# A change to a kernel

A Trainium2 kernel in Tile. Each change is traced through the code before it is run; then its result is given, and at the end why.

## The inputs

From the reference program:

~~~python
D_MODEL = 1024
BATCH = 1
SEQ = 2048
DEPTH = 1
DEC_BATCH = 1
DEC_SEQ = 256
PAST_LEN = 128
HEAD_DIM = 64
M_HEADS = 8
M_WIDTH = M_HEADS * HEAD_DIM
A_HEADS = 8
A_KV_HEADS = 2
A_WIDTH = A_HEADS * HEAD_DIM
KV_WIDTH = A_KV_HEADS * HEAD_DIM
MIX_WIDTH = M_WIDTH + A_WIDTH
N_GATES = 4 * M_HEADS
IN_COLS = 4 * M_WIDTH + N_GATES + A_WIDTH + 2 * KV_WIDTH
D_FF = 2816
CONV_W = 3
GRID_W = 64
CHUNK = 64
Q_BLOCK = 128
ROPE_THETA = 10000.0
EPS = 1e-6
kernel_name = "hybrid_mlstm_gqa_convffn_encoder"
_drawn_inputs = setup_inputs
def setup_inputs(seed: int = 0) -> dict:
    key = jax.random.key(seed)
    ks = jax.random.split(key, 20)
    nrm = jax.random.normal
    f32 = jnp.float32
    forget_bias = jnp.tile(jnp.linspace(3.0, 6.0, M_HEADS, dtype=f32), 2)
    b_gates = jnp.concatenate([
        0.1 * nrm(ks[0], (DEPTH, 2 * M_HEADS), f32),
        forget_bias[None] + 0.1 * nrm(ks[1], (DEPTH, 2 * M_HEADS), f32),
    ], axis=-1)
    conv_center = jnp.array([0.0, 1.0, 0.0], f32).reshape(1, 3, 1)
    return {
        "x_prompt": nrm(ks[2], (BATCH, SEQ, D_MODEL), f32),
        "x_sample": nrm(ks[3], (DEC_BATCH, DEC_SEQ, D_MODEL), f32),
        "w_in": nrm(ks[4], (DEPTH, D_MODEL, IN_COLS), f32) * D_MODEL ** -0.5,
        "b_gates": b_gates,
        "mh_norm_w": 1.0 + 0.05 * nrm(ks[5], (DEPTH, M_WIDTH), f32),
        "q_norm_w": 1.0 + 0.05 * nrm(ks[6], (DEPTH, HEAD_DIM), f32),
        "k_norm_w": 1.0 + 0.05 * nrm(ks[7], (DEPTH, HEAD_DIM), f32),
        "w_out": nrm(ks[8], (DEPTH, MIX_WIDTH, D_MODEL), f32) * MIX_WIDTH ** -0.5,
        "norm1_w": 1.0 + 0.05 * nrm(ks[9], (DEPTH, D_MODEL), f32),
        "norm2_w": 1.0 + 0.05 * nrm(ks[10], (DEPTH, D_MODEL), f32),
        "w_up": nrm(ks[11], (DEPTH, D_MODEL, 2 * D_FF), f32) * D_MODEL ** -0.5,
        "conv_w": conv_center + 0.3 * nrm(ks[12], (DEPTH, CONV_W, 2 * D_FF), f32),
        "conv_b": 0.01 * nrm(ks[13], (DEPTH, 2 * D_FF), f32),
        "w_down": nrm(ks[14], (DEPTH, D_FF, D_MODEL), f32) * D_FF ** -0.5,
        "final_norm_w": 1.0 + 0.05 * nrm(ks[15], (D_MODEL,), f32),
    }
def setup_inputs(seed=0):
    import zlib
    import numpy as np
    out = dict(_drawn_inputs(seed))
    spreads = {}
    factors = {'q_norm_w': 8.0, 'k_norm_w': 8.0, 'conv_b': 7.639, 'mh_norm_w': 3.215}
    for name, (base, spread) in spreads.items():
        noise = np.random.default_rng([zlib.crc32(name.encode()), seed]).standard_normal(out[name].shape)
        drawn = base * np.exp(spread * noise) if base else spread * noise
        out[name] = __import__('jax').numpy.asarray(drawn.astype(out[name].dtype))
    for name, factor in factors.items():
        out[name] = (out[name] * factor).astype(out[name].dtype)
    return out
~~~

## The kernel

This version passes the check below. Parts that the changes do not touch are left out, as marked.

~~~python
from contextlib import ExitStack, nullcontext
import numpy as np
import concourse.bass as bass
import concourse.tile as tile
from concourse import mybir
from concourse.masks import make_identity
F32 = mybir.dt.float32
F32R = mybir.dt.float32r
AF = mybir.ActivationFunctionType
ALU = mybir.AluOpType
AX = mybir.AxisListType
PSUM = bass.MemoryType.PSUM
# ... lines 13 to 18 left out
NT = T // P
NT1 = T1 // P
HD = 64
# ... lines 22 to 32 left out
BT = 256
NB = T // BT
# ... lines 35 to 42 left out
NH = 580
NW = 2 * NH + 1
DT = (0, 2 * NH, T)
HB = BLK // 2
# ... lines 47 to 90 left out
def queue_behind(tc, later, *earlier):
    for e in earlier:
        tc.add_manual_dep(later.ins, e.ins.name,
                          mybir.DependencyInfo(mybir.DependencyClass.NoSync, mybir.DependencyReason.DATA), reason="queue")
# ... lines 95 to 111 left out
        r = pool.tile([P, step], F32, tag="raw", name=f"{name}_{k}", bufs=bufs)
        split(g, hi[:, k:k + step], lo[:, k:k + step], src[:, k:k + step], r, col)
def rstd_cols(g, sp, pp, sqs, n, ptag, name, bufs=1):
# ... lines 115 to 118 left out
    for t in range(k):
        for i, sq in enumerate(sqs):
            g.rs.append(nc.tensor.matmul(ps[:, 504 + 2 * t:506 + 2 * t], sq[:, t * P:(t + 1) * P], g.ones, start=i == 0,
# ... lines 122 to 133 left out
def rstd_bc(g, sp, pp, sqs, n, ptag, name, bufs=1):
    return rstd_rows(g, *rstd_cols(g, sp, pp, sqs, n, ptag, name, bufs), n)
def phase_a(g, tc, sw, st_x, after_x, after_mm, after_pj, wm):
    nc = g.nc
    with ExitStack() as st:
        sp = st.enter_context(tc.tile_pool(name="a_s", bufs=2, reuse_waits="tile"))
        cp = st.enter_context(tc.tile_pool(name="a_c", bufs=1, reuse_waits="tile"))
        pp = st.enter_context(tc.tile_pool(name="a_p", bufs=2, space=PSUM, reuse_waits="tile"))
# ... lines 142 to 217 left out
        def post_a(i, pj):
# ... lines 219 to 230 left out
            xq = sp.tile([P, 10, HD], F32, tag="t2", name=f"qkq{i}", bufs=2)
# ... lines 232 to 235 left out
        def post_b(i, qk, r):
# ... lines 237 to 240 left out
            t2 = sp.tile([P, 10, HD], F32, tag="t2", name=f"t2_{i}", bufs=2)
            def half(t, z):
                return t.rearrange("p h (r z f) -> p h r z f", r=2, z=2)[:, :, :, z, :]
            for a, (h0, h1) in enumerate(((0, 8), (8, 10))):
# ... lines 245 to 247 left out
                for q in range(2):
                    sin = tab[:, ti, a, 1:2, :].rearrange("p h (r z f) -> p h r z f", r=2, z=2)[:, :, :, q, :]
                    nc.vector.tensor_tensor(half(t2[:, h0:h1, :], q), half(xh[:, h0:h1, :], 1 - q),
                                            sin.to_broadcast([P, n, 2, 16]), ALU.mult)
            nc.vector.tensor_tensor(t1, t1, t2, ALU.add)
# ... lines 253 to 347 left out
def gate_math(g, tc):
# ... lines 349 to 356 left out
    with ExitStack() as st:
        sp = st.enter_context(tc.tile_pool(name="g_s", bufs=1, side="right", reuse_waits="tile"))
        pp = st.enter_context(tc.tile_pool(name="g_p", bufs=1, space=PSUM, side="right", reuse_waits="tile"))
# ... lines 360 to 393 left out
        for d in range(2):
            pe.append(pp.tile([P, 2, NT, 8], F32, tag="pb" if d else "pt", name=f"pe{d}"))
# ... lines 396 to 433 left out
def attention(g, tc, s1, s2, pp):
# ... lines 435 to 447 left out
    def load_kv(grp, k0, k1, after=None):
# ... lines 449 to 453 left out
        for t0 in range(0, n, 4):
# ... lines 455 to 471 left out
            parts.append((kk, kl1, vs))
    class HB:
        pass
    def part(s):
        t, r = 0, []
        for q in s.qs:
            r.append((t, q))
# ... lines 479 to 529 left out
    def scores(s, kp):
        N = s.N
        parts = []
        for z in range(2):
# ... lines 534 to 543 left out
            parts.append((ph, pl))
# ... lines 545 to 596 left out
    for n in range(len(hbs)):
# ... lines 598 to 601 left out
        for kp in range(nkp):
            todo.append((cur, kp, scores(cur, kp)))
# ... lines 604 to 639 left out
def mlstm(g, tc, s1, sp, sw, sn, pj_, pm):
# ... lines 641 to 647 left out
    def weights(p):
# ... lines 649 to 656 left out
        for i in range(NT):
            s.C.append(sp.tile([P, 2, 65], F32, tag="C", name=f"C{p}_{i}", bufs=NT))
        for b in range(NB):
            s.kT.append(s1.tile([P, BT], F32, tag="kT", name=f"mkT{p}_{b}", bufs=NB))
            s.qb.append(s1.tile([P, 2, 2, P], F32, tag="qb", name=f"qb{p}_{b}", bufs=NB))
            s.va.append(s1.tile([P, 2, 2, 65], F32, tag="va", name=f"va{p}_{b}", bufs=NB))
# ... lines 663 to 894 left out
def phase_c(g, sn, sp, pp, wps):
# ... lines 896 to 899 left out
    def weights(k, c):
        if k == 0:
            w = wps[k].tile([P, 2, 512], F32R, tag="w", name=f"wo{c}_{k}", bufs=WB)
            wo[k].append(w)
            t = g.raw.tile([P, 512], F32, tag="raw", name=f"ro{c}_{k}", bufs=2)
        else:
            if c % 4 == 0:
                stage.append(sp.tile([P, 4, 512], F32, tag="x", name=f"ro{c}_{k}", bufs=2))
# ... lines 908 to 911 left out
    def loads(s, cs):
        n, b = s.n, s.b
        for c in cs:
# ... lines 915 to 921 left out
            s.mx.append(m)
# ... lines 923 to 1012 left out
OPS = ("11", "21", "t2", "t1", "t3", "22", "t4")
# ... lines 1014 to 1016 left out
def n2_load(g, ops, b, k, engs=("vector", "vector")):
# ... lines 1018 to 1026 left out
    for z in range(0, NCC // 2, 2):
        hi, lo = (ops[k][:, z:z + 2, a, 0:n] for a in range(2))
        nc.sync.dma_start(f32(lo), src[:, z:z + 2, 0:n])
        made.append((nc.scalar.activation(hi, f32(lo), AF.Copy),
                     getattr(nc, engs[z // 2]).tensor_tensor(lo, f32(lo), f32(hi), ALU.subtract)))
    return made
SUMS = {"t1": (0, 0), "t3": (0, 1), "t4": (1, 0), "t2": (1, 1)}
def n2_sums(g, pool, b, c, engs=("gpsimd",) * 4, tag="tc", bufs=3):
# ... lines 1035 to 1037 left out
    for z in range(2):
        rs = []
        for k in range(2):
# ... lines 1041 to 1044 left out
            rs.append(r)
# ... lines 1046 to 1053 left out
    rs = [pool.tile([P, D], F32, tag="raw", name=f"ru{b}_{jj + k}", bufs=2) for k in range(2)]
# ... lines 1055 to 1060 left out
def up_start(g, s1, bank, ops, b, jj, rs=None, behind=()):
# ... lines 1062 to 1067 left out
    a11, a12, a21, a22 = r1[:, 0:h], r1[:, h:D], r2[:, 0:h], r2[:, h:D]
    t1, t2, t4 = (s1[0].tile([P, h], F32, tag="tmp", name=f"tw{k}_{nm}", bufs=3) for k in (1, 2, 4))
    def mul(p, k, src, add=False):
        i = g.nwu = (g.nwu + 1) % WU
        if behind and k in ("t1", "t3", "22", "t4"):
            i = {"t1": 0, "t3": 1, "22": 3, "t4": 4}[k]
            g.nwu = 1
        w = s1[i // 3].tile([P, 2, NCC // 2, P], F32R, tag="wu", name=f"wu{k}_{nm}", bufs=3 if i < 3 else WU - 3)
        hi, lo = (w[:, a].rearrange("p c n -> p (c n)") for a in range(2))
        g.wsplit[k] = (nc.scalar.activation(hi, src, AF.Copy), nc.vector.tensor_tensor(lo, src, f32(hi), ALU.subtract))
        ins = []
        for z in range(2):
            for c in range(NCC // 2):
                for i, (aa, bb) in enumerate(((0, 0), (0, 1), (1, 0))):
                    ins.append(nc.tensor.matmul(p[:, z], w[:, aa, c, :], ops[k][:, c, bb, z * m:z * m + m],
                                                start=c == 0 and i == 0 and not add, stop=c == NCC // 2 - 1 and i == 2,
                                                skip_group_check=add))
        return ins
    p1, p2 = bank("a" + nm)[:, :, 0:m], bank("b" + nm)[:, :, 0:m]
    mul(p1, "11", a11)
    ins21 = mul(p2, "21", a12)
    t = nc.gpsimd.tensor_tensor(t1, a21, a22, ALU.add)
    for e in behind:
        queue_behind(g.tc, t, e)
    nc.gpsimd.tensor_tensor(t2, t1, a11, ALU.subtract)
    nc.gpsimd.tensor_tensor(a21, a11, a21, ALU.subtract)
    nc.gpsimd.tensor_tensor(t4, a12, t2, ALU.subtract)
    def rest(u1, u2):
        u11, u12, u21, u22 = (u[:, k * n:k * n + n].rearrange("p (z t) -> p z t", z=2) for u in (u1, u2) for k in range(2))
        def copy(o, p):
            return nc.scalar.activation(o, p, AF.Copy)
        def add(o, p, q):
            return nc.vector.tensor_tensor(o, p, q, ALU.add)
        copy(u11, p1)
        add(u11, p2, u11)
        ins = mul(p1, "t2", t2, True)
        if behind:
            queue_behind(g.tc, g.rs[0], ins21[13])
            queue_behind(g.tc, ins21[14], g.rs[-1])
            queue_behind(g.tc, g.row, ins[3])
            queue_behind(g.tc, ins[9], g.rowend)
        c12 = g.copy12 = copy(u12, p1)
        p3 = bank("c" + nm)[:, :, 0:m]
        ins1 = mul(p3, "t1", t1)
        g.copy3 = copy(u21, p3)
        ins = mul(p1, "t3", a21, True)
        if behind:
            queue_behind(g.tc, ins[0], ins1[11])
        g.low3 = g.wsplit["t3"][1]
        if behind:
            queue_behind(g.tc, c12, g.wsplit["t1"][0], g.wsplit["t3"][0], *g.late_hi[:2])
            queue_behind(g.tc, g.copy3, c12, *g.late_hi[2:])
            queue_behind(g.tc, g.scaled, g.wsplit["t1"][1], g.wsplit["t3"][1])
        add(u22, p1, u21)
        mul(p3, "22", t4, True)
        g.add12 = add(u12, p3, u12)
        mul(p1, "t4", a22, True)
        g.copy21 = copy(u21, p1)
    return rest
DOPS = ("11", "21", "t4", "t2", "t3", "t1", "22")
def phase_u(g, tc, s1, pd, ops, first):
    nc = g.nc
    ND = T // BLK
    groups = [list(range(j, j + 2)) for j in range(0, NFC, 2)]
    with ExitStack() as st:
        sa = st.enter_context(tc.tile_pool(name="d_a", bufs=1, reuse_waits="tile"))
        for k in range(YB):
            sa.tile([P, BLK], F32, tag="y", name=f"place_y{k}", bufs=YB)
        for k in range(3):
            sa.tile([P, NH], F32, tag="tc", name=f"place_tc{k}", bufs=3)
        sp = st.enter_context(tc.tile_pool(name="d_s", bufs=2, reuse_waits="tile"))
        for k in range(2):
            sp.tile([P, D], F32, tag="raw", name=f"place_raw{k}", bufs=2)
        for k in range(WU - 3):
            sp.tile([P, 2, NCC // 2, P], F32R, tag="wu", name=f"place_wu{k}", bufs=WU - 3)
        for k in range(2):
            sp.tile([P, 2], F32, tag="yc", name=f"place_yc{k}", bufs=2)
        s1.append(sp)
        cp = st.enter_context(tc.tile_pool(name="d_c", bufs=1, reuse_waits="tile"))
        cw = cp.tile([P, 4, 2 * NFC], F32, name="cw")
# ... lines 1148 to 1154 stand in the diff
        for k in range(UB):
            su.tile([P, NW], F32, tag="u", name=f"place_u{k}", bufs=UB)
        sl2 = st.enter_context(tc.tile_pool(name="d_r", bufs=1, reuse_waits="tile"))
        late.update(n2_ops(sl2, 0, ("t3", "t1")))
        late = {k: late[k] for k in LATE}
        made = [m for k, e in zip(LATE, P0) for m in n2_load(g, late, 0, k, engs=e)]
        g.late_hi = [m[0] for m in made[-4:]]
        ops.update(late)
        nc.sync.dma_start(cw, g.conv)
        def bank(nm):
            return banks(g, pd[(g.nbank + 1) // 2 % 2], "p" + nm)
        for b in range(ND):
            nn = DT[b + 1] - DT[b]
            if b:
                ops = n2_ops(s1[0], b, EARLY)
                ops.update(n2_ops(sl, b, ("t4", "22")))
                ops.update(n2_ops(sl2, b, ("t3", "t1")))
# ... lines 1172 to 1185 stand in the diff
                rest(*(u[:, o:o + nn] for u in us))
                while held:
                    queue_behind(tc, held.pop(), g.copy12)
                for tap in g.hold:
# ... lines 1190 to 1198 stand in the diff
                if b:
                    nc.scalar.activation(u[:, 0:NC], carry[:, jj, :], AF.Copy)
                if b < ND - 1:
                    nc.scalar.activation(carry[:, jj, :], u[:, BLK:NW], AF.Copy)
                y = sa.tile([P, BLK], F32, tag="y", name=f"y{b}_{jj}", bufs=YB)
                act = g.act = nc.scalar.activation(y, u[:, 1:1 + BLK], AF.Identity, scale=cw[:, 1, jj:jj + 1], bias=cw[:, 3, jj:jj + 1])
                cut = T1 - b * BLK
                if cut < BLK:
                    yc = sp.tile([P, 2], F32, tag="yc", name=f"yc{b}_{jj}", bufs=2)
                    nc.scalar.activation(yc, y[:, cut - 1:cut + 1], AF.Copy)
                for k, (s, e) in ((0, (0 if b else 1, BLK)), (2, (0, BLK if b < ND - 1 else BLK - 1))):
                    tap = nc.vector.scalar_tensor_tensor(y[:, s:e], u[:, s + k:e + k], cw[:, k, jj:jj + 1], y[:, s:e],
                                                         ALU.mult, ALU.add)
                    g.taps.append(tap)
                if cut < BLK:
# ... lines 1214 to 1221 stand in the diff
                g.stored = nc.gpsimd.dma_start(g.a_d[gi // TG][DOPS.index(k), :, gi % TG, b * HB:(b + 1) * HB], t)
            for gi, gr in enumerate(groups):
                if b < ND - 1 and SG <= gi < SG + NCC // 2:
                    n2_sums(g, sa, b + 1, gi - SG)
                sums = b < ND - 1 and SG <= gi < SG + NCC // 2
                ygs = up(gr[0] + NFC)
                if sums:
                    g.hold = [g.taps[-3]]
                for y in ygs:
                    silu = nc.scalar.activation(y, y, AF.Silu)
                if sums:
                    g.silu = [silu]
                yas = up(gr[0])
                if sums:
                    g.hold = [g.taps[-3]]
                for y, yg in zip(yas, ygs):
                    g.gated.append(nc.vector.tensor_tensor(y, y, yg, ALU.mult))
                b11, b12, b21, b22 = (y[:, k * HB:(k + 1) * HB] for y in yas for k in range(2))
                t1, t2, t4 = (sa.tile([P, NH], F32, tag="tc", name=f"tc{k}_{b}_{gi}", bufs=3)[:, 0:HB] for k in (1, 2, 4))
                store("11", gi, b11)
                nc.gpsimd.tensor_tensor(t1, b12, b11, ALU.subtract)
                nc.gpsimd.tensor_tensor(t2, b22, t1, ALU.subtract)
                for k, t in (("t2", t2), ("21", b21), ("t1", t1)):
                    store(k, gi, t)
                nc.gpsimd.tensor_tensor(b12, b22, b12, ALU.subtract)
                nc.gpsimd.tensor_tensor(t4, b21, t2, ALU.subtract)
                for k, t in (("t3", b12), ("22", b22), ("t4", t4)):
                    store(k, gi, t)
def phase_e(g, tc, pd):
    nc = g.nc
    h = D // 2
    G3 = TW // CG
    with ExitStack() as st:
        sx = st.enter_context(tc.tile_pool(name="e_t", bufs=1, reuse_waits="tile"))
        for k in range(TR):
            sx.tile([P, 2, TG, CG], F32R, tag="t", name=f"place_t{k}", bufs=TR)
        swa = st.enter_context(tc.tile_pool(name="e_w", bufs=1, reuse_waits="tile"))
        for k in range(WRA):
            swa.tile([P, 2, h], F32R, tag="w", name=f"place_wa{k}", bufs=WRA)
        sr = st.enter_context(tc.tile_pool(name="e_r", bufs=1, reuse_waits="tile"))
        for k in range(DW):
            sr.tile([P, h], F32, tag="dw", name=f"place_dw{k}", bufs=DW)
        sc = st.enter_context(tc.tile_pool(name="e_c", bufs=1, reuse_waits="tile"))
        quad = {k: sc.tile([P, 4, TW], F32, name="c%d%d" % k) for k in ((0, 1), (0, 0), (1, 0), (1, 1))}
        sy = st.enter_context(tc.tile_pool(name="e_x", bufs=1, reuse_waits="tile"))
        for k in range(2):
            sy.tile([P, 4, h], F32, tag="x", name=f"place_x{k}", bufs=2)
        sms = {(hf, z): sy.tile([P, CG], F32, tag=f"sm{hf}{z}", name=f"sm{hf}{z}") for hf in range(2) for z in range(G3)}
        for k in range(2):
            sy.tile([P, 4], F32, tag="rcol", name=f"place_rcol{k}", bufs=2)
        swb = st.enter_context(tc.tile_pool(name="e_v", bufs=1, reuse_waits="tile"))
        made, made_w, made_t = [], [], []
        def halves(t, src):
            lo, hi = t[:, 1], t[:, 0]
            return nc.scalar.activation(hi, src, AF.Copy), nc.vector.tensor_tensor(lo, src, f32(hi), ALU.subtract)
        def down(f, o, p):
            return g.w_down[0, (2 * p + f) * P:(2 * p + f + 1) * P, o * h:o * h + h]
        SRC = {"11": (0, 0), "21": (1, 0), "t4": (1, 1)}
        SUM = {"t1": 0, "t2": 1, "t3": 2, "22": 3}
        def sums_load(p):
            r = sy.tile([P, 4, h], F32, tag="x", name=f"ds{p}", bufs=2)
            for k, (f, o) in enumerate(((0, 1), (1, 1), (0, 0), (1, 0))):
                load = nc.gpsimd.dma_start(r[:, k], down(f, o, p))
                if p < 2:
                    queue_behind(tc, load, g.stored)
            return r
        def sums(p, r, k):
            b12, b22, b11, b21 = (r[:, k] for k in range(4))
            o, a, b, op, name = ((b22, b12, b22, ALU.add, "t1"), (b12, b11, b12, ALU.subtract, "t3"),
                                 (b11, b22, b11, ALU.subtract, "t2"), (b21, b21, b11, ALU.subtract, "22"))[k]
            nc.vector.tensor_tensor(o, a, b, op)
            nc.gpsimd.dma_start(g.s_d[SUM[name]][p], o)
        nw = [0]
        def weight(i, p):
            k = DOPS[i]
            n = nw[0] % (WRA + WRB)
            nw[0] += 1
            w = (swa if n < WRA else swb).tile([P, 2, h], F32R, tag="w", name=f"we{k}_{p}", bufs=WRA if n < WRA else WRB)
            r = sr.tile([P, h], F32, tag="dw", name=f"dw{k}_{p}", bufs=DW)
            nc.sync.dma_start(r, down(*SRC[k], p) if k in SRC else g.s_d[SUM[k]][p])
            made.append(halves(w, r))
            if i == 0 and p > 5:
                queue_behind(tc, made[-1][1], g.gated[-2 if p < 9 else -1])
            if i == 0 and p == 8:
                queue_behind(tc, g.taps[-2], made[-1][1])
            if i == 0 and p == 10:
                queue_behind(tc, made[-1][0], g.conv_end)
            if i == 1 and p < 2:
                for a in range(2):
                    queue_behind(tc, made[-1][a], made[made_w[-1]][a], made[made_t[-1]][a])
            made_w.append(len(made) - 1)
            return w
        TS = [(p, min(p + TG, NP)) for p in range(0, NP, TG)]
        def acts(i, z, q):
# ... lines 1316 to 1318 left out
            made_t.append(len(made))
            made.append(halves(t, f32(t[:, 1])))
            if (i, z, q) == (0, 0, 2):
                queue_behind(tc, made[-1][1], g.taps[-4])
            elif i == 0 and z == 1:
                queue_behind(tc, made[-1][0], g.conv_end)
                queue_behind(tc, made[-1][1], g.gated[-1])
            return t
        def spans(hf, z):
            r, c = [], z * CG
            while c < (z + 1) * CG:
                b, o = divmod(c, HB)
                n = min(HB - o, (z + 1) * CG - c)
                r.append((c - z * CG, n, b * BLK + hf * HB + o))
# ... lines 1333 to 1371 left out
        UPD = {"11": [((0, 1), None)], "21": [((0, 0), (0, 1))], "t4": [((1, 0), None)], "t2": [((0, 1), (0, 1))],
# ... lines 1373 to 1389 left out
        queue_behind(tc, g.add12, w0[1], t0[1])
        queue_behind(tc, g.copy21, w0[0], t0[0], w1[0], t1[0])
        queue_behind(tc, g.taps[-4], w1[1], t1[1])
        todo = {}
        SZ = NP * G3
        def at(n, f):
            todo.setdefault(n, []).append(f)
# ... lines 1397 to 1469 left out
def body(tc, aps, phases="abcd"):
# ... lines 1471 to 1475 left out
    with ExitStack() as st:
# ... lines 1477 to 1508 left out
        with ExitStack() as s2:
# ... lines 1510 to 1515 left out
            with ExitStack() as s3:
# ... lines 1517 to 1526 left out
                def wm(c):
                    w = sw.tile([P, 2, 512], F32R, tag="w", name=f"wm0_{c}", bufs=WB)
                    load_split(g, w[:, 0, :], w[:, 1, :], g.w_m[0, c], g.raw, f"rm0_{c}", RST, g.n1w[:, c:c + 1], bufs=2)
                    g.wm0.append(w)
# ... lines 1531 to 1548 left out
        with ExitStack() as s2:
# ... lines 1550 to 1555 left out
            g.nup, g.nwu, g.wsplit = 0, -1, {}
# ... lines 1557 to 1566 left out
            pd.append(pool(s5, "d_v", bufs=1, space=PSUM))
# ... lines 1568 to 1645 left out
~~~

## The check

Each version is built for the chip and then run in the instruction-level simulator with its race detector on. The run must end, and the outputs must be finite and agree with the reference within bounds. A version can fail by a data race, a semaphore race, a deadlock, NaN or inf, wrong values, a read of memory that it has not written, or a refusal by the build. The simulator fills memory that was never written with NaN and refuses most reads of bytes that still belong to an earlier tile. Tile gives a tile its slot at its first write; tiles of one tag take their slots in the order in which the code first writes them, while other ready work may be reordered; a deadlock over slots is found when the kernel is built.

## Change 1, to the kernel above

~~~diff
--- before.py
+++ after.py
@@ -1148,7 +1148,7 @@
         NC = NW - BLK
         carry = cp.tile([P, 2 * NFC, NC], F32, name="carry")
         sl = st.enter_context(tc.tile_pool(name="d_l", bufs=1, reuse_waits="tile"))
-        g.silu, g.mends, g.mended = [], [], False
+        g.silu = []
         g.taps, g.gated, g.hold, held, low = [], [], [], [], []
         late = n2_ops(sl, 0, ("t4", "22"))
         su = st.enter_context(tc.tile_pool(name="d_u", bufs=1, reuse_waits="tile"))
@@ -1172,14 +1172,12 @@
                 for k, e in zip(OPS, P1):
                     held.append(n2_load(g, ops, b, k, engs=e))
                 low[:] = [m[1] for m in held[-1]]
-                taps = g.taps[-2:]
                 held[:] = [held[-1][1][0], g.act]
             def up(j):
                 rest = first.pop(0) if first else up_start(g, s1, bank, ops, b, j)
                 if low and not held:
                     queue_behind(tc, g.wsplit["t4"][1], g.wsplit["11"][1])
                     queue_behind(tc, low[0], g.wsplit["11"][1])
-                    queue_behind(tc, taps[0], low[1])
                     low.clear()
                 us = [su.tile([P, NW], F32, tag="u", name=f"u{b}_{j + k}", bufs=UB) for k in range(2)]
                 o = NC if b else 1
@@ -1190,9 +1188,6 @@
                     queue_behind(tc, tap, g.low3)
                 for silu in g.silu:
                     queue_behind(tc, silu, g.copy12)
-                if g.mends:
-                    queue_behind(tc, g.mends[0], g.copy3)
-                    g.mends, g.mended = [], True
                 g.hold, g.silu = [], []
                 return [conv(j + k, u) for k, u in enumerate(us)]
             def conv(jj, u):
@@ -1214,8 +1209,6 @@
                     for t, k in ((cut - 1, 0), (cut, 2)):
                         act = nc.scalar.activation(y[:, t:t + 1], u[:, t + k:t + k + 1], AF.Identity,
                                                    scale=cw[:, k, jj:jj + 1], bias=yc[:, t - cut + 1:t - cut + 2])
-                        if not g.mended:
-                            g.mends.append(act)
                 g.conv_end = act
                 return y
             def store(k, gi, t):
~~~

### Trace

1. The diff, in order.
 - Hunk 1: `g.silu, g.mends, g.mended = [], [], False` becomes `g.silu = []`. Python state only.
 - Hunk 2a: `taps = g.taps[-2:]` goes. It is a Python list holding two vector instructions.
 - Hunk 2b: `queue_behind(tc, taps[0], low[1])` goes. One NoSync edge.
 - Hunk 3: the block `queue_behind(tc, g.mends[0], g.copy3)` with its reset goes. One NoSync edge between two scalar activations.
 - Hunk 4: `if not g.mended: g.mends.append(act)` goes.
 - No tile, tag, `bufs`, shape, index, operand or engine changes.

2. Does any printed line still read a removed name?
 - `taps` as a bare name was read only by the removed edge. Later lines read `g.taps[-3]`, `g.taps[-4]` and `g.taps[-2]`, and `g.taps` is still initialised and appended in `conv`.
 - `g.mends` and `g.mended` were read at the removed `if g.mends:` and `if not g.mended:`.
 - `g.silu` is set in hunk 1 before its first loop in `up`.
 - `act` is assigned at the centre activation and again in the mend loop, so `g.conv_end = act` stays bound in both blocks.
 - Some lines of `phase_e` and `body` are left out; no printed line there uses the removed names.

3. What did the edges carry? `queue_behind` calls `add_manual_dep` with `DependencyClass.NoSync`, so it emits ordering for the scheduler and no wait. If data safety had rested on such an edge, removal would expose it. That has to be tested place by place.

4. Trips. `NH = 580` gives `NW = 1161`. With D_MODEL tokens aside, SEQ 2048 plus DEC_SEQ 256 gives T = 2304, and `DT` has two spans, so BLK = 1152, NC = 9, ND = 2.
 - For b = 0, `nn` = 1160, o = 1, and cut = 2048 - 0, not below 1152, so there is no mend.
 - For b = 1, `nn` = 1144, o = 9, cut = 896, so every `conv` mends columns 895 and 896.

5. Mend data at b = 1, first conv.
 - The centre activation writes y. Then `nc.scalar.activation(yc, y[:, cut - 1:cut + 1], AF.Copy)` reads y[895:897] before both taps rewrite y.
 - The taps run on vector, and the mend then overwrites y[:, 895] from u[:, 895] with `bias=yc[:, 0:1]`, and y[:, 896] from u[:, 898] with `bias=yc[:, 1:2]`.
 - Could the mend now run before a tap? It writes bytes that the taps read and write, a WAW pair on a pool tile. Tile tracks that from access history and puts a semaphore on it across engines. The removed edge pointed at `g.copy3`, which writes another `u` tile from PSUM; mend and copy3 share no bytes. The order of these two is free.

6. Slot reuse around the mend. `u` has `UB` slots, `yc` 2, `y` `YB`. The mend reads u and yc, so their releases depend on it. If it now issues before copy3, the slots free earlier; if after, the release still waits. No tile is read after release either way.

7. The `taps`/`low` edge at b = 1.
 - `held` is filled, so on the first `up` the test `low and not held` is false; `rest` then pops both. On the second `up` it is true, and the two edges behind `g.wsplit["11"][1]` remain, followed by `low.clear()`.
 - The removed edge put the first of block 0's last two taps behind `low[1]`, the z = 2 low half of the last operand loaded. That tap touches y, u and `cw`; `low[1]` writes an operand tile of the `d_l` or `d_r` or early pools. These are disjoint bytes, so no race opens.
 - `low[1]` overwrites bytes used by block 0 matmuls, and Tile orders that by slot reuse: the new tile's writes wait for the release of block 0's tile.

8. Can less ordering build a cycle? Each tag's first writes still follow code order. Both removed edges constrained an instruction that the code writes earlier (tap, mend) to follow a later one, the kind of edge that can close a cycle. Taking them out leaves a subset of the former constraint graph. The kept edges `wsplit["t4"]` and `low[0]` behind `wsplit["11"]` are unchanged and need neither tap nor mend to come late. No new wait cycle follows.

9. PSUM. `copy3` reads `p3` and the next `mul(p3, "22", t4, True)` overwrites by accumulation; that WAR is on the bank. The mend touches no PSUM. The `start` flags in `mul` are unchanged, and the group order on one bank is held by its tracked writes. The Trainium skill has ScalarE and VectorE as strict FIFO queues, so a changed position there affects time only; data waits come from Tile.

10. Weighing. No certain fault appears and no possible one in the printed lines. The riskiest access is the mend's write of y[:, 895:896] now free of `copy3`; it is closed by the tracked overlap with `scalar_tensor_tensor(y[:, s:e], ...)` and by its operands `u` and `yc`. The remaining doubt is an unseen reader of `g.mends`, or a schedule effect. The forecast is a pass with a somewhat different timing.

Verdict before the run: it passes the check (chance of passing: 94 in 100).

### Result

The version passed the check.

## Why change 1 passed

A near version deadlocked:

~~~text
DeadlockException: Deadlock detected!
Tile u1_1_28583 (needed by I-28736, InstActivation from kernel.py::1202) is waiting for a slot of tag 'u' of pool 'd_u' (bufs=3); all of that tag's slots are held by u1_0_28582, u1_22_28350, u1_23_28351.
Tile ru1_4_29471 (needed by I-29473, InstDMACopy from kernel.py::1056) is waiting for a slot of tag 'raw' of pool 'd_s' (bufs=2); all of that tag's slots are held by ru1_2_28993, ru1_3_28994.
Tile ru1_27_29240 (needed by I-29242, InstDMACopy from kernel.py::1056) is waiting for a slot of tag 'raw' of pool 'd_1' (bufs=2); all of that tag's slots are held by ru1_25_28762, ru1_26_29239.
[cut]
~~~

From that version to this one:

~~~diff
--- before.py
+++ after.py
@@ -1149,5 +1149,5 @@
         carry = cp.tile([P, 2 * NFC, NC], F32, name="carry")
         sl = st.enter_context(tc.tile_pool(name="d_l", bufs=1, reuse_waits="tile"))
-        g.silu, g.mends, g.mended, g.ahead = [], [], False, None
+        g.silu = []
         g.taps, g.gated, g.hold, held, low = [], [], [], [], []
         late = n2_ops(sl, 0, ("t4", "22"))
@@ -1189,11 +1189,4 @@
                 for silu in g.silu:
                     queue_behind(tc, silu, g.copy12)
-                if g.ahead:
-                    queue_behind(tc, g.wsplit["t2"][0], g.ahead)
-                    g.ahead = None
-                if g.mends:
-                    for mend in g.mends:
-                        queue_behind(tc, mend, g.copy3)
-                    g.mends, g.mended, g.ahead = [], True, g.copy3
                 g.hold, g.silu = [], []
                 return [conv(j + k, u) for k, u in enumerate(us)]
@@ -1207,6 +1200,4 @@
                 cut = T1 - b * BLK
                 if cut < BLK:
-                    if g.mends:
-                        g.mends.append(act)
                     yc = sp.tile([P, 2], F32, tag="yc", name=f"yc{b}_{jj}", bufs=2)
                     nc.scalar.activation(yc, y[:, cut - 1:cut + 1], AF.Copy)
@@ -1219,6 +1210,4 @@
                         act = nc.scalar.activation(y[:, t:t + 1], u[:, t + k:t + k + 1], AF.Identity,
                                                    scale=cw[:, k, jj:jj + 1], bias=yc[:, t - cut + 1:t - cut + 2])
-                        if not g.mended:
-                            g.mends.append(act)
                 g.conv_end = act
                 return y
~~~

The delicate place is the `u` tag, whose message gives `bufs=3`, at the start of block 1. `up(22)` fills `u1_22` and `u1_23`. `up(0)` fills `u1_0` and then needs a slot for `u1_1`. `g.copy3 = copy(u21, p3)` writes `u1_1`, because `u21` is the first half of the second tile. A slot comes free only when every reader of `u1_22` or `u1_23` is done, the mends included.

The near version put every entry of `g.mends` behind `g.copy3`: two mends of 22, then the centre activation and two mends of 23. So both tiles were held until `g.copy3`, which needed one of them released. The message shows the slot side of this: `u1_1` waits while `u1_0`, `u1_22` and `u1_23` hold all slots. By the line numbers of the diff, the activation it names, line 1202, is the copy of `carry` into `u1_1`; `g.copy3` writes the same tile and lacks the same slot. The `raw` waits are likely consequences.

The passing kernel queued only `g.mends[0]`, a mend of 22, so `u1_23` could still be released. This version, with `g.silu = []` and no mend block, has no such edge. The removed tap edge was another edge of earlier code behind later code; dropping it adds no wait. Data order between mend, taps and slot reuse stays with Tile's tracked accesses. The deciding rule, that a tile waits for a slot until a holder is released, comes from the message.

On a chip. No chip run of this version is shown, and a pass in the simulator leaves that open.

The trace in hindsight. Step 8 decided it: removed edges made earlier code follow later code, and removal leaves fewer constraints. It did not name the slot cycle.

Step 5 says "The order of these two is free". That holds for `g.mends[0]`, the one mend that the removed edge moved: the kernel passed with it behind `g.copy3`, since `u1_23` could give up its slot. The reason given, that they share no bytes, is not enough as a rule. `g.copy3` writes `u1_1`, which needs the slot of `u1_22` or `u1_23`, and mends read both, so the mends of at least one of these tiles have to precede it.

Step 7 is false in a detail: "`rest` then pops both". The loop `while held:` that pops them stands in `up`, after the call of `rest`.

Step 9 is false: "a changed position there affects time only". In the near version, placing scalar mends behind `g.copy3` deadlocked the build.

The remaining numbers recount correctly: 1161 and 1160 from the printed lines, and 1144, 9 and 896 if `T` is 2304, `BLK` is 1152 and `T1` is 2048, whose lines are left out. The pass settles the doubts about an unseen reader of `g.mends` and about a schedule effect at build.

To carry over. When an edge that queues readers of an old tile behind a later instruction is added, widened or removed, check whether that later instruction writes a tile of the same tag, and whether at least one slot can still be released before it.
